# A change to a kernel

A Trainium2 kernel in Tile. Each change is traced through the code before it is run; then its result is given, and at the end why.

## The inputs

From the reference program:

~~~python
D_MODEL = 1024
BATCH = 1
SEQ = 512
DEPTH = 1
DEC_BATCH = 8
DEC_SEQ = 4
PAST_LEN = 4096
PAGE_SIZE = 128
D_CONV = D_MODEL
CONV_W = 31
HEAD_N = 64
N_HEADS = D_MODEL // HEAD_N
D_R = N_HEADS * HEAD_N
R_DECAY = 64
R_ICLR = 64
R_GATE = 128
N_SHIFT = 3 * D_R + R_DECAY + R_ICLR + R_GATE
N_IN = 2 * D_CONV + N_SHIFT + 2 * D_MODEL
D_FF = 4 * D_MODEL
RMS_EPS = 1e-6
LN_EPS = 1e-5
GN_EPS = 64e-5
kernel_name = "conformer_rwkv7_gated_hybrid_step"
_drawn_inputs = setup_inputs
def setup_inputs(seed: int = 0) -> dict:
    key = jax.random.key(seed)
    ks = jax.random.split(key, 40)
    f32 = jnp.float32
    nrm = lambda i, shape, s: (jax.random.normal(ks[i], shape, f32) * s)
    gain = lambda i, shape: 1.0 + nrm(i, shape, 0.05)
    L = DEPTH
    return {
        "x_prompt": nrm(0, (BATCH, SEQ, D_MODEL), 1.0),
        "x_sample": nrm(1, (DEC_BATCH, DEC_SEQ, D_MODEL), 1.0),
        "state_conv": nrm(2, (L, DEC_BATCH, CONV_W - 1, D_CONV), 0.5),
        "state_shift": nrm(3, (L, DEC_BATCH, D_MODEL), 1.0),
        "state_wkv": nrm(4, (L, DEC_BATCH, N_HEADS, HEAD_N, HEAD_N), 1.0),
        "pre_mix_g": gain(5, (L, D_MODEL)),
        "post_mix_g": gain(6, (L, D_MODEL)),
        "pre_ffn_g": gain(7, (L, D_MODEL)),
        "post_ffn_g": gain(8, (L, D_MODEL)),
        "w_in": nrm(9, (L, D_MODEL, N_IN), D_MODEL ** -0.5),
        "conv_w": nrm(10, (L, CONV_W, D_CONV), CONV_W ** -0.5),
        "conv_b": nrm(11, (L, D_CONV), 0.02),
        "conv_ln_g": gain(12, (L, D_CONV)),
        "conv_ln_b": nrm(13, (L, D_CONV), 0.02),
        "w_conv_out": nrm(14, (L, D_CONV, D_MODEL), D_CONV ** -0.5),
        "shift_mu": jax.random.uniform(ks[15], (L, N_SHIFT), f32),
        "decay_base": -1.0 + nrm(16, (L, D_R), 0.5),
        "w_decay_up": nrm(17, (L, R_DECAY, D_R), 0.1),
        "iclr_base": nrm(18, (L, D_R), 0.1),
        "w_iclr_up": nrm(19, (L, R_ICLR, D_R), 0.1),
        "w_gate_up": nrm(20, (L, R_GATE, D_R), R_GATE ** -0.5),
        "k_k": 0.85 + nrm(21, (L, N_HEADS, HEAD_N), 0.05),
        "k_a": gain(22, (L, N_HEADS, HEAD_N)),
        "r_k": nrm(23, (L, N_HEADS, HEAD_N), 0.1),
        "lnx_g": gain(24, (L, D_R)),
        "lnx_b": nrm(25, (L, D_R), 0.02),
        "w_rwkv_out": nrm(26, (L, D_R, D_MODEL), D_R ** -0.5),
        "w_out": nrm(27, (L, D_MODEL, D_MODEL), D_MODEL ** -0.5),
        "w_ff_up": nrm(28, (L, D_MODEL, D_FF), D_MODEL ** -0.5),
        "w_ff_down": nrm(29, (L, D_FF, D_MODEL), D_FF ** -0.5),
    }
def setup_inputs(seed=0):
    import zlib
    import numpy as np
    out = dict(_drawn_inputs(seed))
    spreads = {}
    factors = {'conv_ln_b': 4.848, 'k_k': 4.028, 'lnx_b': 5.97}
    for name, (base, spread) in spreads.items():
        noise = np.random.default_rng([zlib.crc32(name.encode()), seed]).standard_normal(out[name].shape)
        drawn = base * np.exp(spread * noise) if base else spread * noise
        out[name] = __import__('jax').numpy.asarray(drawn.astype(out[name].dtype))
    for name, factor in factors.items():
        out[name] = (out[name] * factor).astype(out[name].dtype)
    return out
~~~

## The kernel

This version passes the check below. Parts that the changes do not touch are left out, as marked.

~~~python
import math
from contextlib import ExitStack, nullcontext
import concourse.bass as bass
import concourse.tile as tile
from concourse import mybir
from concourse._compat import with_exitstack
F32 = mybir.dt.float32
F32R = mybir.dt.float32r
AF = mybir.ActivationFunctionType
ALU = mybir.AluOpType
MULT, ADD, SUB = ALU.mult, ALU.add, ALU.subtract
D = 1024
KT = 8
T = 512
NB = 8
TS = 4
N2 = T + NB * TS
N1 = N2 + NB
NPAIR = 8
C = 64
NC = T // C
CW = 31
EXT = CW - 1 + T + NB * (CW - 1 + TS)
SEG = CW - 1 + TS
RMS_EPS, LN_EPS, GN_EPS, KK_EPS = 1e-6, 1e-5, 64e-5, 1e-24
# ... lines 26 to 32 stand in the diff
SHARE = 0.4
S1 = ((0, 276), (276, 276))
S2 = ((0, 272), (272, 272))
VECS = [("pre_mix_g", 8), ("post_mix_g", 8), ("pre_ffn_g", 8), ("post_ffn_g", 8), ("conv_b", 8),
        ("conv_ln_g", 8), ("conv_ln_b", 8), ("decay_base", 8), ("iclr_base", 8), ("k_k", 8),
        ("k_a", 8), ("r_k", 8), ("lnx_g", 8), ("lnx_b", 8), ("shift_mu", 26)]
# ... lines 39 to 44 left out
CONSTS = [("ident", 128), ("mask", 128), ("maskS", 64), ("maskK", 128), ("maskB", 64), ("blk1", 128), ("cent", 128), ("blkm", 128),
          ("avg", 128), ("bmask", 8), ("eye", 256), ("scan", N2)]
# ... lines 47 to 53 left out
def hybrid_step(ctx: ExitStack, tc: tile.TileContext, xT, hist, s0, win, wco, wro, wo, wup, wdn, lora,
                vecs, convw, cst, yo, convo, shifto, wkvp, wkvs):
    nc = tc.nc
    PSUM = bass.MemoryType.PSUM
    act = nc.scalar.activation
    tt, stt, ts = nc.vector.tensor_tensor, nc.vector.scalar_tensor_tensor, nc.vector.tensor_scalar
    ins = lambda x: getattr(x, "ins", x)
    def st2(out, in0, in1, op):
        stt(out=out, in0=in0, scalar=1.0, in1=in1, op0=MULT, op1=op)
    cp = ctx.enter_context(tc.tile_pool(name="cp", bufs=1))
    pg = ctx.enter_context(tc.tile_pool(name="pg", bufs=16))
# ... lines 65 to 71 stand in the diff
    cs = cp.tile([128, NCONST], F32, name="cs")
    cw = cp.tile([128, KT, CW], F32, name="cw")
    omu = cp.tile([128, 26], F32, name="omu")
    ts(omu, vt[:, VOFF["shift_mu"]:VOFF["shift_mu"] + 26], -1.0, 1.0, MULT, ADD)
    oka = cp.tile([128, 8], F32, name="oka")
    ts(oka, vt[:, VOFF["k_a"]:VOFF["k_a"] + 8], -1.0, 1.0, MULT, ADD)
    epst = cp.tile([128, 6], F32, name="epst")
    for i, e in enumerate((RMS_EPS, LN_EPS, GN_EPS, -KK_EPS, KK_EPS * 2.0 ** 20, 10 * math.log(2.0))):
        nc.vector.memset(epst[:, i:i + 1], e)
    rms_eps, ln_eps, gn_eps, kk_neg, kk_eps, kk_log = (epst[:, i:i + 1] for i in range(6))
# ... lines 82 to 89 left out
    def rsqrt(rs, x, eps, t):
        tact(LNEXP, rs, x, AF.Ln, bias=eps)
        tact(LNEXP, rs, rs, AF.Exp, scale=-0.5)
        act(t, rs, AF.Square, scale=math.sqrt(0.5))
        stt(out=t, in0=x, scalar=eps, in1=t, op0=ADD, op1=MULT)
        stt(out=rs, in0=t, scalar=1.5, in1=rs, op0=SUB, op1=MULT)
    def con(name):
        o = COFF[name]
        return cs[:, o:o + dict(CONSTS)[name]]
    ident, mask, maskS = con("ident"), con("mask"), con("maskS")
    def wraw(src):
        raw = wp.tile([128, KT * 128], F32, name="raw", tag="raw", bufs=WR)
# ... lines 102 to 105 left out
    def wsplit(raw, paged=None, lower=nc.vector):
# ... lines 107 to 122 left out
        ps = pool.tile([128, 512], F32, name=tag, tag=tag)[:, 0:m]
# ... lines 124 to 130 left out
    def part_mm(*args):
        for _ in part_steps(*args):
            pass
    def linear(w, xs, split, evac, pool=pl, tag="lin"):
# ... lines 135 to 143 left out
        tt(out=lo, in0=src, in1=hi.bitcast(F32), op=SUB)
# ... lines 145 to 160 left out
    seen, new = {}, []
# ... lines 162 to 173 left out
            for _ in part_steps(ready[n], h, s, o, m, evac, pl, "lin"):
# ... lines 175 to 193 left out
    with tc.tile_pool(name="p0", bufs=1) as p0, tc.tile_pool(name="q0", bufs=1, space=PSUM) as q0:
# ... lines 195 to 203 left out
        rs, rt = (p0.tile([128, N1], F32, name=n) for n in ("rs", "rt"))
        hfs = [p0.tile([128, N1], F32, name=f"hf{k}") for k in range(KT)]
        with start:
            for s, (o, m) in enumerate(S1):
                q = slice(o, o + m)
                ps = q0.tile([128, 512], F32, name=f"ss{s}")
                for k in range(KT):
                    sq = p0.tile([128, 276], F32, name="sq", bufs=4)
# ... lines 212 to 228 left out
    def sv(t):
        return t[:, T:N2].rearrange("p (b t) -> p b t", t=TS)
# ... lines 231 to 253 left out
    conv_steps = convolutions()
# ... lines 255 to 262 left out
    with ExitStack() as c1:
        P = lambda name, bufs: c1.enter_context(tc.tile_pool(name=name, bufs=bufs))
        p1 = P("p1", 1)
        p2 = P("p2", 2)
        qb = c1.enter_context(tc.tile_pool(name="qb", bufs=1, space=PSUM))
        qc = c1.enter_context(tc.tile_pool(name="qc", bufs=1, space=PSUM))
        page = lambda tag, pool=p1, dt=F32: pool.tile([128, N2], dt, name=tag, tag=tag)
        aux, ytx = dict(pool=qc, tag="aux"), dict(pool=qc, tag="yt")
# ... lines 271 to 280 left out
        nc.vector.tensor_reduce(out=first16, in_=con("bmask")[:, 0:4], op=ADD, axis=mybir.AxisListType.X)
# ... lines 282 to 289 left out
        zar = p1.tile([128, NB, 16], F32, name="zar")
        nc.gpsimd.memset(zar, 0.0)
        zbk = p1.tile([128, 2, 64], F32, name="zbk")
# ... lines 293 to 295 left out
        def mixer(j, dst):
            nc.vector.memset(dst[:, 0:1], 0.0)
            mu, om = vec("shift_mu", j), omu[:, j:j + 1]
            def evac(s, ps, o, m):
# ... lines 300 to 321 left out
        def glu_sig():
            if "fresh" in glu:
                j, sg = glu.pop("fresh")
                tact(SIG, sg[:, 0:N2], sg[:, 0:N2], AF.Sigmoid)
                new.append(("sig", j))
        def glu_gate(j):
            sg = page("gsg", cv)
            glu["fresh"], glu["sg"] = (j, sg), sg
            yield from win_steps(8 + j, S2, lambda s, ps, o, m: nc.scalar.copy(sg[:, o:o + m], ps))
        def glu_val(j, sg):
            if j >= UB:
                yield ("conv", j - UB)
            u = cv.tile([128, EXT], F32, name="u", bufs=UB)
            nc.gpsimd.memset(u[:, 0:CW - 1], 0.0)
            useg = u[:, CW - 1 + T:EXT]
            nc.sync.dma_start(useg, hist[:, j, :])
            def evac(s, ps, o, m):
                n = min(m, T - o)
                tt(out=u[:, CW - 1 + o:CW - 1 + o + n], in0=ps[:, 0:n], in1=sg[:, o:o + n], op=MULT)
                if s:
                    tt(out=useg.rearrange("p (b f) -> p b f", f=SEG)[:, :, CW - 1:SEG],
                       in0=ps[:, n:m].rearrange("p (b t) -> p b t", t=TS), in1=sv(sg), op=MULT)
            yield from win_steps(j, S2, evac)
            nc.sync.dma_start(convo[j], u[:, T:EXT])
            us.append(u)
            new.append(("u", j))
        ch3 = lambda t: t[:, 0:T].rearrange("p (c t) -> p c t", c=NC)
        H = (slice(0, 64), slice(64, 128))
        pgs, fs, ys = {}, {}, {}
        def sum_steps(lhsT, x, evac, pool, tag):
            for s, (o, m) in enumerate(S2):
                ps = pool.tile([128, 512], F32, name=tag, tag=tag)[:, 0:m]
# ... lines 354 to 360 stand in the diff
            glu_sig()
            yield
            for i in range(2):
                split_hl(up[0][H[i], i, :], up[1][H[i], i, :], lraw[H[i]])
            yield
            ap_ = p1.tile([128, 2 * N2], F32, name="ap", tag="ap")
            sg, a, pin = page("sg"), ap_[:, 0:N2], ap_[:, N2:2 * N2]
            for i, (d, b) in enumerate(((sg, "decay_base"), (a, "iclr_base"))):
# ... lines 369 to 375 stand in the diff
            epp = ep[:, 0:e0].rearrange("p (c t) -> p c t", c=NC)
            eps = ep[:, e0:e0 + 40].rearrange("p (b f) -> p b f", f=TS + 1)
            nc.vector.memset(epp[:, :, 0:1], 1.0)
            nc.vector.memset(eps[:, :, 0:1], 1.0)
            yield
            yield ("K", p)
            k = pgs["k"]
            k2 = page("k2")
# ... lines 384 to 390 stand in the diff
            st2(kp[:, 0:N2], k[:, 0:N2], kp[:, 0:N2], MULT)
            tact(LN, rs[:, 0:N2], rs[:, 0:N2], AF.Ln, scale=2.0 ** 20, bias=kk_eps)
            yield
            tact(EXP, rs[:, 0:N2], rs[:, 0:N2], AF.Exp, scale=-0.5, bias=kk_log)
            yield
            tact(EXP, pin[:, 0:N2], sg[:, 0:N2], AF.Exp, scale=CDEC)
            kk = page("kk")
            stt(out=kk[:, 0:N2], in0=k[:, 0:N2], scalar=vec("k_k", p), in1=rs[:, 0:N2], op0=MULT, op1=MULT)
            yield
            tact(EXP, epp[:, :, 1:C + 1], ch3(sg), AF.Exp, scale=-CDEC)
            st2(a[:, 0:N2], a[:, 0:N2], pin[:, 0:N2], MULT)
            yield
# ... lines 403 to 410 stand in the diff
                    lambda out, in0, in1: nc.gpsimd.tensor_tensor(out=out, in0=in0, in1=in1, op=MULT))
            for i in range(2):
                nc.gpsimd.memset(LR[H[1 - i], :, :, i, :], 0.0)
            for n in range(3):
                for i, mul in enumerate(mul2):
                    q = H[i]
                    if n == 0:
                        mul(BK[q, :, i, :], ch3(kk)[q], ch3(a)[q])
                    elif n == 1:
# ... lines 420 to 427 stand in the diff
                mul(LR[q, :, 1, i, :], ch3(r)[q], epp[q, :, 1:C + 1])
            yield
            rk = k
            stt(out=rk[:, 0:N2], in0=r[:, 0:N2], scalar=vec("r_k", p), in1=kp[:, 0:N2], op0=MULT, op1=MULT)
            yield
            NQ = p2.tile([128, NC, 2, 2, 64], F32, name="NQ")
            nd = p1.tile([128, NC, 32], F32, name="nd")
            for g in range(2):
                c4 = slice(4 * g, 4 * g + 4)
                ps = qb.tile([128, 4, 2, 2, 64], F32, name="pb", tag="pb")
                for c in range(4):
                    nc.tensor.matmul(ps[:, c], BK[:, 4 * g + c], LR[:, 4 * g + c], start=True, stop=True)
                    if c < 3:
                        yield
                for w in range(4):
                    q = slice(32 * w, 32 * w + 32)
                    nc.scalar.copy(nd[q, c4], ps[q, :, 0, w // 2, 32 * (w % 2):32 * (w % 2) + 32])
                yield
                tt(out=NQ[:, c4], in0=ps, in1=maskD.unsqueeze(1).to_broadcast([128, 4, 2, 2, 64]), op=MULT)
                for i in range(2):
                    yield
                    z = H[1 - i]
                    tt(out=LR[z, c4, :, i, :], in0=ps[z, :, :, i, :], op=MULT,
                       in1=mask[z].rearrange("p (a t) -> p a t", a=2).unsqueeze(1).to_broadcast([64, 4, 2, 64]))
                yield
            pc = p2.tile([128, NC], F32, name="pc")
            nc.scalar.copy(pc, epp[:, :, C])
            ar = p1.tile([128, 2, 32], F32, name="ar")
            a3 = ar.rearrange("p a (b t) -> p a b t", t=TS)
            st2(a3[:, 0], sv(kk), eps[:, :, 0:TS], MULT)
            st2(a3[:, 1], sv(r), eps[:, :, 1:TS + 1], MULT)
            yield
            for i in range(2):
                q = H[i]
                nc.scalar.copy(zar[q, :, 8 * i:8 * i + 8].rearrange("p b (a t) -> p a b t", a=2), a3[q])
                for e, (m0, m1) in enumerate(((kk, a), (kp, pin))):
                    nc.gpsimd.tensor_tensor(out=zbk[q, i, 32 * e:32 * e + 32], in0=m0[q, T:N2], in1=m1[q, T:N2],
                                            op=MULT)
# ... lines 466 to 472 stand in the diff
            f, v, rk = fs[p], pgs["v"], pgs["k"]
            bon = f["bon"] = p2.tile([128, N2], F32, name="bon")
            yield from sum_steps(con("blk1"), rk, lambda s, ps, o, m: tt(out=bon[:, o:o + m], in0=ps,
                                                                       in1=v[:, 64 + o:64 + o + m], op=MULT), **aux)
# ... lines 477 to 483 stand in the diff
            R = p1.tile([128, 8, 32], F32, name="R")
            nc.scalar.copy(R, con("eye").rearrange("p (j t) -> p j t", j=8))
            half = lambda t, d, o, n: bass.AP(tensor=t.tensor, offset=t.offset + o, ap=[t.ap[0], [d, 2], *n])
            for s in range(15):
                nj, n = s // 4 + 1, 15 - s
                tmp = p1.tile([128, 64], F32, name="rt")
                tv = tmp[:, 0:2 * nj * n].rearrange("p (a j t) -> p a j t", a=2, j=nj)
                rv = half(R, 144, s + 1, [[32, nj], [1, n]])
                tt(out=tv, in0=half(R, 144, s, [[32, nj], [0, n]]),
                   in1=half(nt, 528, 33 * s + 1, [[0, nj], [1, n]]), op=MULT)
                tt(out=rv, in0=rv, in1=tv, op=SUB)
                yield
            td = p1.tile([128, NC, 32], F32, name="td", tag="nd")
            nc.vector.transpose(td.rearrange("p c (j g) -> p j c g", g=4), R.rearrange("p j t -> p (j t)"))
# ... lines 498 to 505 stand in the diff
                nc.scalar.copy(DT64[q, :, o:o + 32], td[q])
                nc.gpsimd.tensor_copy(D64[q, :, o:o + 32], rd[q])
                yield
            def product(lhsT, rhs, out):
                ps = qb.tile([128, NC, 64], F32, name="pb", tag="pb")
                for c in range(NC):
                    nc.tensor.matmul(ps[:, c, :], lhsT(c), rhs[:, c, :], start=True, stop=True)
                    if c % 2 and c < NC - 1:
# ... lines 514 to 516 left out
            def to_m(ps):
                for i in range(2):
                    nc.scalar.copy(MT[H[i], :, i, :], ps[H[i]])
            yield from product(lambda c: NQ[:, c, 0], DT64, to_m)
            x = D64
            for it in range(3):
                def to_x(ps):
                    if it < 2:
                        tt(out=xn, in0=D64, in1=ps, op=SUB)
# ... lines 526 to 532 stand in the diff
        def tokens(p):
            BK, v = fs[p]["BK"], pgs["v"]
            BKt = p1.tile([128, NC, 128], F32, name="BKt")
            for g in range(2):
                ps = qc.tile([128, 4, 128], F32, name="ch", tag="ch")
                for c in range(4):
                    nc.tensor.transpose(ps[:, c, :], BK[:, 4 * g + c].rearrange("p a t -> p (a t)"), ident)
                nc.scalar.copy(BKt[:, 4 * g:4 * g + 4, :], ps)
                yield
            SV = p1.tile([128, NC + 1, 2, 64], F32, name="SV")
            for g in range(3):
                ps = qc.tile([128, 4, 128], F32, name="ch", tag="ch")
                for w in range(4 * g, min(4 * g + 4, NC + 1)):
                    nc.tensor.transpose(ps[:, w - 4 * g, :], v[:, 64 * w:64 * w + 128], ident)
                if g < 2:
                    nc.scalar.copy(SV[64:128, 4 * g:4 * g + 4, 0, :], ps[64:128, :, 0:64])
                lo, hi = max(1, 4 * g), min(4 * g + 4, NC + 1)
                nc.scalar.copy(SV[0:64, lo - 1:hi - 1, 1, :], ps[0:64, lo - 4 * g:hi - 4 * g, 64:128])
                yield
            nc.gpsimd.memset(SV[0:64, 0, 0, :], 0.0)
# ... lines 553 to 560 stand in the diff
                if c % 4 == 0:
                    yt = qc.tile([128, 4, 128], F32, name="yt", tag="yt")
                ch = qc.tile([128, 4, 128], F32, name="ch", tag="ch")
                xs = p1.tile([128, 128], F32, name="xs")
                sP = p1.tile([128, 128], F32, name="sP")
                sv_ = SV[:, c].rearrange("p a v -> p (a v)")
                nc.tensor.matmul(ch[:, 0, :], LR[:, c, 0], sv_, start=True, stop=True)
                nc.scalar.copy(xs, ch[:, 0, :])
                nc.tensor.matmul(yt[:, c % 4, :], sv_, LR[:, c, 1], start=True, stop=False,
                                 skip_group_check=True)
                nc.scalar.mul(sP, sv_, pc[:, c:c + 1])
                yield
                nc.tensor.matmul(ch[:, 2, :], NQ[:, c, 0], xs, start=True, stop=True)
                for i in range(2):
                    nc.scalar.mul(SV[H[i], c, i, :], ch[H[i], 2, B[i]], -1.0)
                yield
                nc.tensor.matmul(ch[:, 1, :], BKt[:, c, :], sv_, start=True, stop=True)
                nc.tensor.matmul(yt[:, c % 4, :], sv_, NQ[:, c, 1], start=False, stop=True,
                                 skip_group_check=True)
                for i in range(2):
                    stt(out=SV[H[i], c + 1, i, :], in0=ch[H[i], 1, B[i]], scalar=pc[H[i], c:c + 1],
                        in1=sP[H[i], B[i]], op0=MULT, op1=ADD)
                if c % 4 == 3:
                    for i in range(2):
                        nc.scalar.copy(y[H[i], 64 * c - 192:64 * c + 64].rearrange("p (c t) -> p c t", c=4),
                                       yt[H[i], :, B[i]])
                yield
            for i in range(2):
                nc.sync.dma_start(wkvp[p, H[i], :], SV[H[i], NC, i, :])
        def sample(p):
            f, y = fs[p], ys[p]
            ps = qc.tile([128, 512], F32, name="aux", tag="aux")
            zb = zbk.rearrange("p a b -> p (a b)")
            nc.tensor.matmul(ps[:, 0:64], zb, f["ar"].rearrange("p a b -> p (a b)"), start=True, stop=True)
# ... lines 595 to 605 left out
            zbt = p1.tile([128, 128], F32, name="zbt")
            nc.scalar.copy(zbt, ps[:, 128:256])
            uv = p1.tile([128, 128], F32, name="uv")
# ... lines 609 to 611 left out
            sx = p1.tile([128, NB + 1, 64], F32, name="st")
# ... lines 613 to 616 left out
            xy = qc.tile([128, 512], F32, name="aux", tag="aux")
            xv = xy[:, 0:128].rearrange("p (g b t) -> p g b t", g=4, b=NB)
            nc.tensor.matmul(xy[:, 0:128], uv, smk.rearrange("p a t -> p (a t)"), start=True, stop=False,
                             skip_group_check=True)
            for b in range(NB):
                nc.tensor.matmul(xv[:, :, b, :], sx[:, b:b + 2, :], zar[:, b, :], start=False, stop=b == NB - 1,
# ... lines 623 to 625 left out
            xc = p1.tile([128, 128], F32, name="xc")
            nc.scalar.copy(xc, xy[:, 0:128])
            yield
            nc.tensor.transpose(xy[:, 128:256], xc, ident)
            nx = p1.tile([128, 64], F32, name="nx")
            nc.scalar.mul(nx, xy[:, 128:192], -1.0)
            yield
            z = nx
            for it in range(TS - 1):
                nc.tensor.matmul(xy[:, 256:320], sm, z, start=True, stop=True)
                if it < TS - 2:
                    zn = p2.tile([128, 64], F32, name="zn")
                    tt(out=zn, in0=nx, in1=xy[:, 256:320], op=SUB)
                    z = zn
                else:
                    for i in range(2):
                        q = slice(64 * i, 64 * i + 32)
                        tt(out=uv[q, 0:64], in0=nx[q, :], in1=xy[q, 256:320], op=SUB)
# ... lines 644 to 652 stand in the diff
            ps = qc.tile([128, NB, 64], F32, name="aux", tag="aux")
            nc.tensor.matmul(ps.rearrange("p b v -> p (b v)"), zbt, ux.rearrange("p b v -> p (b v)"),
                             start=True, stop=True)
            tt(out=st, in0=ps, in1=st, op=ADD)
            nc.gpsimd.tensor_tensor(out=st, in0=st, in1=f["epS"].unsqueeze(2).to_broadcast([128, NB, 64]), op=MULT)
# ... lines 658 to 665 stand in the diff
            llo = p1.tile([128, 128], F32R, name="llo")
            yield
            split_hl(lhi, llo, lraw)
            yield
            yc, sq = page("t0", cv), page("t1", cv)
            def cevac(s, ps, o, m):
                act(sq[:, o:o + m], ps, AF.Square)
# ... lines 673 to 679 stand in the diff
            yield
            o = yc[:, 0:N2]
            st2(o, o, rs[:, 0:N2], MULT)
            yield
            act(o, o, AF.Identity, scale=vec("lnx_g", p), bias=vec("lnx_b", p))
            yield
            st2(o, o, f["bon"], ADD)
            yield
            for s, (oo, m) in enumerate(S2):
                yield from part_steps([(lhi, llo)], [lg], s, oo, m,
# ... lines 690 to 699 stand in the diff
                yield ("front", p)
                yield ("W", p)
                yield from value(p)
                yield from sample(p)
        def chains():
            for p in range(NPAIR):
                yield ("front", p)
# ... lines 707 to 722 stand in the diff
                    yield ("exp", p)
                    pgs["r"] = page("sg")
                    yield from win_steps(16 + p, S1, mixer(p, pgs["r"]))
                elif b == "W":
                    if p:
                        yield ("tok", p - 1)
                        yield ("smp", p - 1)
                    v = pgs["v"] = p1.tile([128, 128 + T], F32, name="v")
                    nc.gpsimd.memset(v[:, 0:64], 0.0)
                    nc.gpsimd.memset(v[:, 64 + N2:128 + T], 0.0)
                    yield from win_steps(32 + p, S1, mixer(16 + p, v[:, 64:64 + N2]))
                elif b == "g":
                    yield from glu_gate(glu["g"])
                    glu["g"] += 1
                elif b == "v":
                    yield ("sig", glu["v"])
                    yield from glu_val(glu["v"], glu["sg"])
                    glu["v"] += 1
                else:
                    yield from gate(int(b, 16))
                if p is not None:
                    new.append((b, p))
                    n[b] += 1
        def merge(streams, linear, conv):
# ... lines 747 to 801 left out
            at = {g: 0.0 for g in (*streams, linear, conv)}
            need = dict.fromkeys(at)
            while linear in at or any(g in at for g in streams):
                now, lin = free.get(PE, 0.0), open_(linear)
                ready = [g for g in streams if open_(g) and at[g] <= now]
                if ready and not (lin and owed > 0):
                    owed += SHARE * advance(ready[0])
                elif open_(conv) and free.get(DVE, 0.0) <= now:
                    advance(conv)
                elif lin:
                    owed = max(0.0, owed - advance(linear))
# ... lines 813 to 816 left out
        run(glu_gate(0))
        glu_sig()
        run(glu_val(0, glu["sg"]))
        run(glu_gate(1))
        glu.update(g=2, v=1)
# ... lines 822 to 837 stand in the diff
    def acc_sq(acc, j, src, q, first=None):
        if first or first is None and j == 0:
            act(acc[:, q], src[:, q], AF.Square)
        else:
            sq = temp("sq")
            act(sq[:, q], src[:, q], AF.Square)
            tt(out=acc[:, q], in0=acc[:, q], in1=sq[:, q], op=ADD)
    def rstd(rs, acc, eps, s):
        t = temp("rt")
        f32sum(con("avg"), acc, S2[s:s + 1],
               lambda _, ps, o, m: rsqrt(rs[:, o:o + m], ps, eps, t[:, o:o + m]), **aux)
    def rstd_sum(rs, src, eps, s):
        o, m = S2[s]
        ps = ql.tile([128, 512], F32, name="aux", tag="aux")[:, 0:m]
        for j in range(KT):
            sq = temp("sq")
            act(sq[:, 0:m], src[j][:, o:o + m], AF.Square)
            nc.tensor.matmul(ps, con("avg"), sq[:, 0:m], start=j == 0, stop=j == KT - 1)
        t = temp("rt")
        rsqrt(rs[:, o:o + m], ps, eps, t[:, o:o + m])
# ... lines 858 to 862 left out
    for j in range(KT):
        o = page("o")
# ... lines 865 to 872 left out
    with tc.high_priority(offset=-CP):
        run(conv_steps)
    with tc.high_priority(offset=HP):
        acc, mean = keep("acc", "acc"), keep("mean", "rs2")
        tt(out=acc[:, ALL], in0=cts[0][:, ALL], in1=cts[1][:, ALL], op=ADD)
# ... lines 878 to 884 left out
        rs = keep("rs", "rs")
        for s in range(2):
            rstd(rs, acc, ln_eps, s)
        for j, c in enumerate(cts):
            tt(out=c[:, ALL], in0=c[:, ALL], in1=rs[:, ALL], op=MULT)
            tact("silu_and_others", c[:, ALL], c[:, ALL], AF.Silu, scale=nvec("conv_ln_g", j), bias=vec("conv_ln_b", j))
    gs = [gate_in(KT + j, page("ga")) for j in range(KT)]
    chl = [hilo(c[:, ALL], N2, fp) for c in cts]
    mhl = []
    for j in range(KT):
        g = gs[j]
        hl = pair_hl(pg)
        def evac(s, ps, o, m):
            q = slice(o, o + m)
            tt(out=g[:, q], in0=ps, in1=g[:, q], op=MULT)
            tt(out=g[:, q], in0=g[:, q], in1=ms[j][:, q], op=ADD)
            split_hl(hl[0][:, q], hl[1][:, q], g[:, q])
        linear(wload(wco[j]), chl, S2, evac)
        mhl.append(hl)
    x1 = [cg.tile([128, N2], F32, name="m", tag="cg") for _ in range(KT)]
    ws = [wload(wo[j], fp if j < KT - 1 else None) for j in range(KT)]
    def x_half(s):
        out = []
        for j in range(0, KT, 2):
            t = page("xt")
            for i, (o, m) in enumerate(S2):
                nc.sync.dma_start(t[:, o:o + m], xT[:, j + i, HALF[s]])
                out.append(t[:, o:o + m])
        return out
    xs = [x_half(0), None]
    acc, xacc, rs, rs2 = (keep(n, n) for n in ("acc", "xacc", "rs", "rs2"))
    h2 = mhl
# ... lines 917 to 923 stand in the diff
        rstd(rs, acc, rms_eps, s)
        for j in range(KT):
            t = x1[j][:, q]
            stt(out=t, in0=t, scalar=nvec("post_mix_g", j), in1=rs[:, q], op0=MULT, op1=MULT)
            tt(out=t, in0=t, in1=xs[s][j], op=ADD)
            if s == 0:
                acc_sq(xacc, j, x1[j], q)
        if s == 0:
            rstd(rs2, xacc, rms_eps, s)
        else:
            rstd_sum(rs2, x1, rms_eps, s)
        for j in range(KT):
            hf = temp("h2")
            stt(out=hf[:, q], in0=x1[j][:, q], scalar=nvec("pre_ffn_g", j), in1=rs2[:, q], op0=MULT, op1=MULT)
            split_hl(h2[j][0][:, q], h2[j][1][:, q], hf[:, q])
    def up_evac(hi, lo):
        def evac(s, ps, o, m):
            q = slice(o, o + m)
            t = cv.tile([128, EXT], F32, name="ff", tag="u", bufs=UB)
            act(t[:, q], ps, AF.Relu)
            act(hi[:, q], t[:, q], AF.Square)
            act(t[:, q], t[:, q], AF.Square)
            tt(out=lo[:, q], in0=t[:, q], in1=hi[:, q].bitcast(F32), op=SUB)
        return evac
    w_out(0, range(KT))
    first = [wload(wup[j], fp) for j in range(NPG)]
    norms(0)
    first.append(wload(wup[NPG]))
    w_out(1, (KT - 1, *range(KT - 1)))
    xs[1] = x_half(1)
    first.append(wload(wup[NPG + 1]))
    first += [wload(wup[j], fp) for j in range(NPG + 2, NFIRST)]
# ... lines 956 to 966 stand in the diff
        def evac(s, ps, o, m):
            q = slice(o, o + m)
            tt(out=f[:, q], in0=ps, in1=f[:, q], op=ADD)
            acc_sq(acc, j, f, q)
        return evac
    for half in range(2):
        fhl = [None] * 16
        if half == 0:
            fhl[:NFIRST] = fhl0
        for j in range(NFIRST if half == 0 else 0, 16):
            fhl[j] = pair_hl(fp)
            linear(wload(wup[16 * half + j]), h2, S2, up_evac(*fhl[j]))
        if half:
            acc, rs = keep("facc", "acc"), keep("frs", "rs")
        for j in range(KT if half == 0 else KT - 2):
            w = wload(wdn[j, 2 * half]) + wload(wdn[j, 2 * half + 1])
            if half == 0:
                f = cv.tile([128, N2], F32, name="f", tag=("gsg", "g")[j]) if j < 2 else \
                    keep("f", ("xacc", "rs2")[j - 2]) if j < 4 else page("f")
                linear(w, fhl, S2, lambda s, ps, o, m: nc.scalar.copy(f[:, o:o + m], ps))
                part.append(f)
            else:
                linear(w, fhl, S2, down(j))
    last = [(j, wload(wdn[j, 2], pg) + wload(wdn[j, 3], pg)) for j in (KT - 2, KT - 1)]
# ... lines 991 to 997 stand in the diff
            stt(out=f, in0=f, scalar=nvec("post_ffn_g", j), in1=rs[:, q], op0=MULT, op1=MULT)
            tt(out=f, in0=f, in1=x1[j][:, q], op=ADD)
            nc.sync.dma_start(yo[:, j, q], f)
def _consts(np):
    s, t = np.arange(64)[:, None], np.arange(64)[None, :]
# ... lines 1003 to 1005 left out
    same = s // TS == t // TS
# ... lines 1007 to 1013 left out
    blk1 = np.kron(np.eye(2), np.ones((64, 64)))
    cent = np.eye(128) - blk1 / 64
    avg = np.full((128, 128), 1.0 / D)
    bmask = np.tile(np.kron(np.eye(NB), np.ones((TS, 1))), (4, 1))
# ... lines 1018 to 1020 left out
    scan[:, 0:T:C] = 0
    scan[:, T:N2:TS] = 0
    v = dict(ident=np.eye(128), mask=mask, maskS=maskS, maskK=maskK, maskB=maskB, blk1=blk1, cent=cent, blkm=blk1 / 64, avg=avg,
             bmask=bmask, eye=eye, scan=scan)
    return np.concatenate([v[n] for n, _ in CONSTS], 1).astype(np.float32)
def kernel(**inputs):
# ... lines 1027 to 1029 left out
    I = {k: np.asarray(v) for k, v in inputs.items()}
    def blocks(w):
        kk, n = w.shape
# ... lines 1033 to 1052 left out
    args = [nc.dram_tensor(k, a.shape, mybir.dt.from_np(a.dtype), kind="ExternalInput").ap()
            for k, a in arrays.items()]
    args += [nc.dram_tensor(k, s, F32, kind="ExternalOutput").ap() for k, s in outs.items()]
# ... lines 1056 to 1058 left out
    tok = lambda a: np.moveaxis(np.asarray(a), (1, 0), (-2, -1)).reshape(a.shape[2:] + (D,))
    y = tok(res["yo"])
    cv = tok(res["convo"].transpose(1, 0, 2))
# ... lines 1062 to 1068 left out
~~~

## The check

Each version is built for the chip and then run in the instruction-level simulator with its race detector on. The run must end, and the outputs must be finite and agree with the reference within bounds. A version can fail by a data race, a semaphore race, a deadlock, NaN or inf, wrong values, a read of memory that it has not written, or a refusal by the build. The simulator fills memory that was never written with NaN and refuses most reads of bytes that still belong to an earlier tile. Tile gives a tile its slot at its first write; tiles of one tag take their slots in the order in which the code first writes them, while other ready work may be reordered; a deadlock over slots is found when the kernel is built. The race detector takes semaphore waits and drains, with what follows from them, as order. Queue order serves between TensorE's matmuls and transposes, except in the row-tile case below; on another engine it does not order a compute instruction's write after an earlier compute instruction's read, whatever the distance. It also counts as data races, when nothing orders them, two engines on one PSUM bank and 32-partition quadrant, reads included; two matmuls from different row tiles of one tiling mode into one bank and quadrant; and two Pool instructions in which different Q7 cores both read or both write the same 16 partitions, the cores being counted from each operand's start partition. A wait on an engine's compute instruction covers its earlier compute instructions. Most reads of SBUF or PSUM bytes last written under another tensor's name are refused, padding included.

## Change 1, to the kernel above

~~~diff
--- before.py
+++ after.py
@@ -26,7 +26,7 @@
 CDEC = math.exp(-0.5)
 NFP, NFIRST, NPG, UB = 44, 6, 2, 2
 CP, HP, HN = 300, 900, 130
-WB, WL, WR = 2, 2, 2
+LOOK, PUMP, WB, WL, WR = 1, 5, 2, 2, 2
 PE, ACT, DVE, SP = (getattr(mybir.EngineType, e) for e in ("PE", "Activation", "DVE", "SP"))
 LATE = 0.1
 SEQ = "K0RWv1gK2" "RWvg3K" "RWvg4K" "RWvg5K" "RWvg6K" "RWvg7K" "RWv8K" "RW9ab" "cdef"
@@ -65,7 +65,7 @@
     cg = ctx.enter_context(tc.tile_pool(name="cg", bufs=8))
     cv = ctx.enter_context(tc.tile_pool(name="cv", bufs=1))
     wp = ctx.enter_context(tc.tile_pool(name="wp", bufs=WB))
-    pl = ctx.enter_context(tc.tile_pool(name="pl", bufs=3, space=PSUM))
+    pl = ctx.enter_context(tc.tile_pool(name="pl", bufs=2, space=PSUM))
     dr = ctx.enter_context(tc.tile_pool(name="dr", bufs=1, space=bass.MemoryType.DRAM))
     vt = cp.tile([128, NV], F32, name="vt")
     nc.scalar.dma_start(vt, vecs)
@@ -354,7 +354,7 @@
                 nc.tensor.matmul(ps, lhsT, x[:, o:o + m], start=True, stop=True)
                 evac(s, ps, o, m)
                 yield
-        def front(p):
+        def rates(p):
             lraw = page("k2")[:, 0:128]
             nc.sync.dma_start(lraw, lora[p, :, 0:128])
             yield
@@ -369,7 +369,7 @@
                 for s, (o, m) in enumerate(S2):
                     yield from part_steps([(up[0][:, i], up[1][:, i])], [ld], s, o, m,
                                           lambda s, ps, o, m: tact(SIG, d[:, o:o + m], ps, AF.Sigmoid, bias=vec(b, p)),
-                                          qc, "aux")
+                                          qc, "ax")
             nc.vector.tensor_tensor_scan(sg[:, 0:N2], con("scan"), sg[:, 0:N2], 0.0, MULT, ADD)
             ep = p1.tile([128, NC * (C + 1) + 40], F32, name="ep")
             e0 = NC * (C + 1)
@@ -384,7 +384,7 @@
             act(k2[:, 0:N2], k[:, 0:N2], AF.Square, scale=vec("k_k", p))
             yield
             rs = page("rs")
-            yield from sum_steps(con("blk1"), k2, lambda s, ps, o, m: act(rs[:, o:o + m], ps, AF.Relu, bias=kk_neg), **aux)
+            yield from sum_steps(con("blk1"), k2, lambda s, ps, o, m: act(rs[:, o:o + m], ps, AF.Relu, bias=kk_neg), qc, "ax")
             kp = page("k2")
             act(kp[:, 0:N2], a[:, 0:N2], AF.Identity, scale=vec("k_a", p), bias=oka[:, p:p + 1])
             yield
@@ -403,8 +403,11 @@
             tact(EXP, eps[:, :, 1:TS + 1], sv(sg), AF.Exp, scale=-CDEC)
             new.append(("exp", p))
             yield
-            if p:
-                yield ("tok", p - 1)
+            pgs["pre"] = ep, epp, eps, a, pin, kk, kp
+            new.append(("pre", p))
+        def front(p):
+            ep, epp, eps, a, pin, kk, kp = pgs["pre"]
+            k = pgs["k"]
             BK = p1.tile([128, NC, 2, 64], F32, name="BK")
             LR = p2.tile([128, NC, 2, 2, 64], F32, name="LR")
             mul2 = (lambda out, in0, in1: st2(out, in0, in1, MULT),
@@ -420,8 +423,7 @@
                         mul(BK[q, :, 1 - i, :], ch3(kp)[q], ch3(pin)[q])
                     else:
                         mul(LR[q, :, 0, i, :], ch3(kk)[q], epp[q, :, 0:C])
-                yield
-            yield ("R", p)
+                yield ("R", p)
             r = pgs["r"]
             for i, mul in enumerate(mul2):
                 q = H[i]
@@ -466,7 +468,7 @@
             epS = p1.tile([128, NB], F32, name="epS")
             nc.scalar.copy(epS, eps[:, :, TS])
             f = fs[p] = dict(LR=LR, NQ=NQ, BK=BK, pc=pc, ar=ar, epS=epS)
-            ys[p] = p2.tile([128, N2], F32, name="y")
+            ys[p] = p2.tile([128, N2 - T], F32, name="yS")
             new.append(("front", p))
             yield from inverse(p, NQ, nd)
         def value(p):
@@ -477,7 +479,8 @@
             new.append(("bon", p))
             nc.scalar.copy(vpad[:, :, 32:64], v[:, 64 + T:64 + N2].unsqueeze(1).to_broadcast([128, 2, 32]))
         def inverse(p, NQ, nd):
-            nt = p1.tile([128, 2 * N2], F32, name="nt", tag="ap")[:, 0:1024].rearrange("p (s t) -> p s t", s=32)
+            nx = p1.tile([128, 1024], F32, name="nx")
+            nt = nx.rearrange("p (s t) -> p s t", s=32)
             nc.vector.transpose(nt.rearrange("p s t -> p t s"),
                                 nd.rearrange("p c t -> p t c").unsqueeze(3).to_broadcast([128, 32, NC, 4]))
             yield
@@ -498,8 +501,7 @@
             rd = p1.tile([128, NC, 32], F32, name="rd", tag="R")
             nc.vector.transpose(rd.rearrange("p c t -> p (c t)"), td.rearrange("p c t -> p (c t)"))
             yield
-            sq3 = lambda tag: page(tag)[:, 0:T].rearrange("p (c t) -> p c t", c=NC)
-            DT64 = sq3("rs")
+            DT64, xn = (nx[:, o:o + T].rearrange("p (c t) -> p c t", c=NC) for o in (0, T))
             nc.gpsimd.memset(DT64, 0.0)
             for w in range(4):
                 q, o = slice(32 * w, 32 * w + 32), 32 * (w % 2)
@@ -526,7 +528,6 @@
                     else:
                         for i in range(2):
                             tt(out=NQ[H[i], :, 0, i, :], in0=D64[H[i]], in1=ps[H[i]], op=SUB)
-                xn = sq3(("kk", "k2")[it]) if it < 2 else None
                 yield from product(lambda c: MT[:, c], x, to_x)
                 x = xn
             new.append(("inv", p))
@@ -553,8 +554,8 @@
             nc.gpsimd.memset(SV[64:128, 0, 1, :], 0.0)
             new.append(("tok", p))
             return BKt, SV
-        def chain(p, BKt, SV):
-            f, y = fs[p], ys[p]
+        def chain(p, BKt, SV, y):
+            f = fs[p]
             LR, NQ, pc = f["LR"], f["NQ"], f["pc"]
             B = (slice(0, 64), slice(64, 128))
             for c in range(NC):
@@ -644,9 +645,9 @@
                 yield
             nc.tensor.matmul(xy[:, 320:384], uv, smb.rearrange("p a t -> p (a t)"), start=True, stop=True)
             for i in range(2):
-                tt(out=y[H[i], T:N2], in0=xy[0:64, 320 + 32 * i:352 + 32 * i],
+                tt(out=y[H[i], :], in0=xy[0:64, 320 + 32 * i:352 + 32 * i],
                    in1=xc[0:64, 64 * i + 32:64 * i + 64], op=ADD)
-            ux = page("sg")[:, 0:512].rearrange("p (b v) -> p b v", b=NB)
+            ux = page("k")[:, 0:512].rearrange("p (b v) -> p b v", b=NB)
             nc.gpsimd.tensor_tensor(out=ux, in0=uv[:, 0:64].unsqueeze(1).to_broadcast([128, NB, 64]),
                                     in1=con("bmask").unsqueeze(2).to_broadcast([128, NB, 64]), op=MULT)
             yield
@@ -658,8 +659,8 @@
             nc.sync.dma_start(wkvs[p], st)
             new.append(("smp", p))
             yield
-        def groupnorm(p):
-            f, y = fs[p], ys[p]
+        def groupnorm(p, y):
+            f = fs[p]
             lraw = p1.tile([128, 128], F32, name="lraw")
             nc.sync.dma_start(lraw, lora[p, :, 128:256])
             lhi = p1.tile([128, 128], F32R, name="lhi")
@@ -673,7 +674,7 @@
                 nc.scalar.copy(yc[:, o:o + m], ps)
             yield from sum_steps(con("cent"), y, cevac, **ytx)
             yield
-            rs = page("t2", cv)
+            rs = sq
             yield from sum_steps(con("blkm"), sq,
                                  lambda s, ps, o, m: tact(LNEXP, rs[:, o:o + m], ps, AF.Ln, bias=gn_eps), **ytx)
             tact(LNEXP, rs[:, 0:N2], rs[:, 0:N2], AF.Exp, scale=-0.5)
@@ -690,10 +691,16 @@
                                       lambda s, ps, oo, m: tt(out=yc[:, oo:oo + m], in0=ps, in1=yc[:, oo:oo + m], op=MULT),
                                       qc, "yt")
             nc.sync.dma_start(o_dr[p], o)
+        def all_rates():
+            for p in range(NPAIR):
+                if p:
+                    yield ("front", p - 1)
+                yield from rates(p)
         def fronts():
             for p in range(NPAIR):
                 if p:
-                    yield ("smp", p - 1)
+                    yield ("tok", p - 1)
+                yield ("pre", p)
                 yield from front(p)
         def samples():
             for p in range(NPAIR):
@@ -707,16 +714,18 @@
                 yield ("W", p)
                 BKt, SV = yield from tokens(p)
                 yield ("inv", p)
-                yield from chain(p, BKt, SV)
-                yield ("bon", p)
-                yield from groupnorm(p)
+                y = page("y")
+                yield from chain(p, BKt, SV, y)
+                yield ("smp", p)
+                nc.scalar.copy(y[:, T:N2], ys[p])
+                yield from groupnorm(p, y)
         def linears():
             n = dict(K=0, R=0, W=0)
             for b in SEQ:
                 p = n.get(b)
                 if b == "K":
                     if p:
-                        yield ("bon", p - 1)
+                        yield ("smp", p - 1)
                     pgs["k"] = page("k")
                     yield from win_steps(24 + p, S1, mixer(8 + p, pgs["k"]))
                 elif b == "R":
@@ -822,16 +831,19 @@
         seen.update(dict.fromkeys(new, 0.0))
         new.clear()
         with tc.manual_schedule(engines={PE, ACT, DVE, mybir.EngineType.Pool}):
-            merge([fronts(), chains(), samples()], linears(), conv_steps)
+            merge([all_rates(), fronts(), chains(), samples()], linears(), conv_steps)
     c2 = ctx.enter_context(ExitStack())
     fp = c2.enter_context(tc.tile_pool(name="fp", bufs=NFP))
     ql = c2.enter_context(tc.tile_pool(name="ql", bufs=2, space=PSUM))
+    pl2 = c2.enter_context(tc.tile_pool(name="pl2", bufs=3, space=PSUM))
+    linear = lambda w, xs, split, evac: [part_mm(w, xs, s, o, m, evac, pl2, "lin") for s, (o, m) in enumerate(split)]
     page = lambda name: fp.tile([128, N2], F32, name=name, tag="pg")
     keep = lambda name, tag: fp.tile([128, N2], F32, name=name, tag=tag, bufs=1)
     lc = [0]
     def temp(name):
         lc[0] += 1
-        return cv.tile([128, N2], F32, name=name, tag=("t0", "t1", "t2")[lc[0] % 3])
+        pool, tag = ((cv, "t0"), (cv, "t1"), (fp, "t2"))[lc[0] % 3]
+        return pool.tile([128, N2], F32, name=name, tag=tag, bufs=1)
     aux = dict(pool=ql, tag="aux")
     ALL = slice(0, N2)
     HALF = tuple(slice(o, o + m) for o, m in S2)
@@ -917,7 +929,7 @@
     def w_out(s, order):
         q = HALF[s]
         for j in order:
-            part_mm(ws[j], mhl, s, *S2[s], lambda s, ps, o, m: nc.scalar.copy(x1[j][:, q], ps), pl, "lin")
+            part_mm(ws[j], mhl, s, *S2[s], lambda s, ps, o, m: nc.scalar.copy(x1[j][:, q], ps), pl2, "lin")
             acc_sq(acc, j, x1[j], q, j == order[0])
     def norms(s):
         q = HALF[s]
@@ -956,11 +968,11 @@
     fhl0 = []
     for j in range(NFIRST):
         fhl0.append(pair_hl(fp))
-        part_mm(first[j], h2, 0, *S2[0], up_evac(*fhl0[j]), pl, "lin")
+        part_mm(first[j], h2, 0, *S2[0], up_evac(*fhl0[j]), pl2, "lin")
     with tc.high_priority(offset=HN):
         norms(1)
     for j in range(NFIRST):
-        part_mm(first[j], h2, 1, *S2[1], up_evac(*fhl0[j]), pl, "lin")
+        part_mm(first[j], h2, 1, *S2[1], up_evac(*fhl0[j]), pl2, "lin")
     part = []
     def down(j):
         f = part[j]
@@ -991,7 +1003,7 @@
     for s in range(2):
         q = HALF[s]
         for j, w in last:
-            part_mm(w, fhl, s, *S2[s], down(j), pl, "lin")
+            part_mm(w, fhl, s, *S2[s], down(j), pl2, "lin")
         rstd(rs, acc, rms_eps, s)
         for j in range(KT):
             f = part[j][:, q]
~~~

### Trace

**Step 1. The hunks in order.**
- `LOOK, PUMP` are new constants; no printed line uses them.
- PSUM pool `pl` goes from 3 to 2 slots.
- `front` is split. `rates(p)` runs to the `exp` marker, with tag `ax` in `qc` instead of `aux`. `front(p)` takes its tiles from `pgs["pre"]`.
- `yield ("R", p)` moves into the `n` loop, and the `tok` wait moves to `fronts`.
- `ys[p]` shrinks to [128, 32], tag `yS`.
- `inverse` takes `nx = p1.tile([128, 1024], F32, name="nx")` for `nt`, `DT64` and `xn`, and gives up `ap`, `rs`, `kk`, `k2`.
- `chain` and `groupnorm` take `y = page("y")`. `sample` writes the small `ys[p]`, and `ux` moves from tag `sg` to `k`.
- `groupnorm` sets `rs = sq`, and `t2` leaves `cv` for `fp`.
- `all_rates` is a fourth stream, and `K` waits on `smp` instead of `bon`.
- The later phase gets PSUM pool `pl2` and a new `linear`.

**Step 2. PSUM.** In the mixer phase `pb` holds 4·2·2·64·4 = 4096 bytes, two banks. `qc` holds `ch`, `yt`, `aux`, `ax`, four banks. `pl` holds two. The sum is 8 of 8. Later `pl` 2, `ql` 2 and `pl2` 3 make 7. Both fit.

**Step 3. SBUF.** Mixer phase: `t2` −2176; two `y` −4352 against two `yS` +256; the new `y` +2176; `nx` +4096 less whatever an existing `nx` tag already held. The net is at most 0 bytes. Later phase: `t2` only changes pool, 2176 for 2176. Space does not grow.

**Step 4. Do `rates(p+1)` overwrite tiles that `front(p)` still needs?** `all_rates` yields `("front", p - 1)` first. `front` reads `kk, a, kp, pin, ep, r` up to `epS`, then executes `new.append(("front", p))`. All those reads are issued before the marker, and `inverse` no longer uses these tags. Closed by that append.

**Step 5. Does tag `k` hold two live tiles?** `ux = page("k")` in `sample(p)` follows `yield from value(p)`, whose `sum_steps` is the last reader of `rk`. The next `pgs["k"]` waits on `("smp", p - 1)`, appended after `ux` is used. So k(p), ux(p), k(p+1) come in sequence.

**Step 6. Tail of `y`.** `sample` writes all 32 columns of `ys[p]`, both halves through `H[i]`. `chains` waits `("smp", p)` and copies them into `y[:, T:N2]`. `chain` writes columns 0 to 511 in two copies of 256. `groupnorm` therefore reads 544 written columns. With `rs = sq`, each `Ln` overwrites only columns whose matmul has already read them.

**Step 7. `glu_sig` under the new timing.** After trip 0 pops `fresh`, `rates(1)` may call `glu_sig` before `glu_gate(2)` has set it. Then `sig 2` comes from `rates(2)`, which needs only `front(1)`, hence R1, which `SEQ` places before the second `v`. The same lag works to the end: `sig 7` comes from `rates(7)`, after `front(6)`. No cycle over markers arises there. A call that falls inside `glu_gate(2)`, between setting `fresh` and its evacuations, would sigmoid a page not yet filled. That depends on the left-out clock of `merge`, so it stays possible only.

**Step 8. Is the `nx` tag private to `inverse`?** `sample` contains, unchanged:

`nx = p1.tile([128, 64], F32, name="nx")`
`nc.scalar.mul(nx, xy[:, 128:192], -1.0)`

Both tiles come from `p1`, which has `bufs` 1. Variable and name are both `nx`, and no `tag` is given, so the default tag is the same. There is one slot, 4096 bytes, for two tiles.

**Step 9. Can the two be live together?** For pair 0, `fronts` appends `("front", 0)` and goes straight into `inverse(0)`, whose first `nc.vector.transpose` into `nt` takes the slot. `samples` waits on `("front", 0)` and `("W", 0)`, then runs `value(0)` and `sample(0)`. Among the printed lines nothing there waits on `("inv", 0)`; only `chains` does. The left-out lines inside `sample` cannot be read.

`inverse` then has 15 recurrence trips with a yield each, the `td`/`rd` transposes, the `DT64` fill, the product into `MT`, and three more products. Every product has intermediate yields. The slot's bytes are needed throughout: `nt` in the 15 trips, `DT64` as rhs of the first product, `xn` as `out` for `it` 0 and 1 and rhs for `it` 1 and 2.

`sample` reaches its `nx` after the `zb` products and two visible yields around `xc`, plus those in left-out lines. W follows R directly in `SEQ`, so it is filled in while `front` finishes. `merge` advances any open stream whose `at` has come, so whenever `inverse` waits on DVE, `samples` can step. Reaching `nx` inside the inverse is the expected interleaving. The reverse order cannot occur within a pair, as `inverse` begins at the marker that `sample` waits for.

**Step 10. What does that interleaving do?** Engine order is fixed by `manual_schedule` for PE, ACT, DVE and Pool, so code order is queue order. Suppose `nc.scalar.mul(nx, ...)` is emitted while `inverse` is in trip 7. It must wait until the big `nx` is released, that is until its last product has read `xn`. That product needs `MT`, written by `nc.scalar.copy(MT[H[i], :, i, :], ps[H[i]])`, which is queued on ACT behind the waiting `mul`. ACT waits for PE and PE for ACT: a cycle.

If the `mul` lands after `to_m`, the next `sample` matmul, `nc.tensor.matmul(xy[:, 256:320], sm, z, ...)`, reads `nx` on PE. Emitted before the last `inverse` product, it blocks that product, and the cycle closes on PE instead. Only a `sample` that reaches these lines after practically the whole inverse escapes.

**Step 11. Middle and last trips.** For pair 4, `K` of pair 5 waits on `smp 4`, so `inverse(5)` starts after `sample(4)` has finished; across pairs there is no overlap. Within each pair, through 7, the two streams run side by side again. All eight pairs would have to miss the window.

**Step 12. `nx` inside `inverse`.** `DT64` overwrites `nt` columns 0 to 511 after the last `half(nt, ...)` read, within one tile whose accesses are tracked. For `it` = 1, `xn` is overwritten only after all eight matmuls of its product have fed `ps`. The values are sound.

**Step 13. Later phase.** `linear` is now a four-argument lambda; every printed later call passes four. `temp` asks `bufs=1` from `fp` for `t2`, one slot as before. No fault found.

**Step 14. Forecast.** The strongest fault is the shared one-slot tag `nx` between `inverse(p)` and `sample(p)`, which run concurrently with no wait between them, under fixed engine order. The slot cycle should be found at build. The `glu_sig` timing of step 7 is weaker. Escape would need an unseen wait in `sample`, or a merge that always finishes `inverse` first.

Verdict before the run: it deadlocks (chance of passing: 14 in 100).

### Result

The version deadlocked.

~~~text
DeadlockException: Deadlock detected!
Tile lraw_3047 (needed by I-3048, InstDMACopy from kernel.py::665) is waiting for a slot of tag 'lraw' (without tag= or offset=, a tile's tag is its name) of pool 'p1' (bufs=1); all of that tag's slots are held by lraw_2072.
Tile raw_1450 (needed by I-1451, InstDMACopy from kernel.py::102) is waiting for a slot of tag 'raw' (without tag= or offset=, a tile's tag is its name) of pool 'wp' (bufs=2); all of that tag's slots are held by raw_1074, raw_1159.
Tile st_2232 (needed by I-2234, InstDMACopy from kernel.py::616) is waiting for a slot of tag 'st' (without tag= or offset=, a tile's tag is its name) of pool 'p1' (bufs=1); all of that tag's slots are held by st_1336.
Tile nx_1392 (needed by I-1393, InstActivation from kernel.py::632) is waiting for a slot of tag 'nx' (without tag= or offset=, a tile's tag is its name) of pool 'p1' (bufs=1); all of that tag's slots are held by nx_1236.
If the tiles on a line above must be live at the same time, raise bufs= for their tag or give some of them another tag.
  line 1068, in kernel: with tile.TileContext(nc) as tc:
~~~

## Trying a fix

Steps 8 to 10 found it: in the message's last tile line, nx_1392, sample's tile written by I-1393, the InstActivation at line 632, waits for p1's single nx slot, which inverse's nx_1236 holds. The repair must separate the tags; the new 1024-column tile is the one to rename.

~~~diff
--- before.py
+++ after.py
@@ -480,5 +480,5 @@
             nc.scalar.copy(vpad[:, :, 32:64], v[:, 64 + T:64 + N2].unsqueeze(1).to_broadcast([128, 2, 32]))
         def inverse(p, NQ, nd):
-            nx = p1.tile([128, 1024], F32, name="nx")
+            nx = p1.tile([128, 1024], F32, name="ninv")
             nt = nx.rearrange("p (s t) -> p s t", s=32)
             nc.vector.transpose(nt.rearrange("p s t -> p t s"),
~~~

With its own tag, the inverse's tile no longer stands before sample's nx, so the ACT wait at line 632 should go; the waits on lraw, raw and st likely follow from it. The new slot adds 256 bytes, which brings step 3's net against the passing kernel to 0. The glu_sig window of step 7 remains the chief risk: a sigmoid might read a page before its evacuations. Unseen stream timing keeps the odds moderate. Chance of passing: 72 in 100.

The patched version passed the check.

The run confirms that one separate tag removes the deadlock; this patched version was not run on a chip. The patch cures the fault: the two tiles no longer share a slot. It keeps every hunk of the change but for that name and adds no wait, and `inverse(p)` and `sample(p)` may still overlap. The `glu_sig` risk that the try called chief did not show in this order; no line was added against it. The try says that the repair "must separate the tags"; that is too strict. The message also names raising `bufs=` for the tag, and a wait of `samples` for `("inv", p)` before `sample(p)` would order the two uses, at the price of their overlap. Neither was run.

## Why change 1 failed

A tile without `tag=` or `offset=` takes its name as its tag, as the message states, and in a one-buffer pool two such tiles of one name, with no `bufs=` of their own, share one slot. The second one's first write then waits for the last use of the first, and under fixed engine order that write, or an instruction that needs it, can stand in a queue ahead of that use or of work that the use needs. In the kernel before the change `nt` lived in tag `ap`, `DT64` in `rs` and `xn` in `kk` and `k2`; printed code used tag `nx` only in `sample`.

On a chip. The build stops while the instructions are being ordered, so no program exists and nothing reaches a chip.

The trace in hindsight. The trace's forecast was right. Step 8 decided it, by reading the two equal names and the missing `tag=`.

Two steps are false in a detail. Step 9 says `sample` reaches `nx` after "two visible yields around `xc`": one printed yield lies between the `xc` copy and the `mul`, and the other follows the `mul`. Step 6 says "two copies of 256": it is two per partition half, four in all.

The message confirms the holder and the waiter. It leaves open which branch of step 10 occurred, ACT or PE. The failing build does not show whether step 11's later pairs would have met the same wait.

Steps 7, 9 and 10 rest partly on the left-out body of `merge`. The patched version keeps the `glu_sig` lines as the change left them and passed, so step 7's doubt did not come true in the order that was built. That does not show the lines safe under another order.

To carry over. When a scratch tile gets a new name without `tag=`, look for the same tag of the same pool in every concurrently issued stream, and count the tag's slots. Where the slots are too few, check whether the holder's last use depends on work queued behind the other tile's first write, or behind an instruction that needs that write. If it does, under fixed engine order, the build deadlocks.
